# A change to a kernel

A Trainium2 kernel in Tile. Each change is traced through the code before it is run; then its result is given, and at the end why.

## The reference

~~~python
import numpy as np
def setup_inputs():
    batch, m, k, n = 16, 512, 512, 512
    return {
        "a": np.random.randn(batch, k, m).astype(np.float32),
        "b": np.random.randn(batch, n, k).astype(np.float32),
    }
def reference(a: np.ndarray, b: np.ndarray) -> np.ndarray:
    return np.matmul(a.transpose(0, 2, 1), b.transpose(0, 2, 1)).astype(np.float32)
import numpy as _np_drawn
_drawn = setup_inputs
def setup_inputs():
    _np_drawn.random.seed(27415084)
    return _drawn()
~~~

## The kernel

This version passes the check below.

~~~python
from contextlib import ExitStack
import concourse.bass as bass
import concourse.tile as tile
from concourse import bass_utils, mybir
from concourse.masks import make_identity
from concourse._compat import with_exitstack
@with_exitstack
def kernel_body(
    ctx: ExitStack,
    tc: tile.TileContext,
    a: bass.AP,
    b: bass.AP,
    out: bass.AP,
):
    nc = tc.nc
    P = 128
    B, K, M = a.shape
    _, N, _ = b.shape
    KO = K // P
    KJ = KO // 2
    MO = M // P
    NR = 2 * N // P
    assert B % 2 == 0 and B > 8
    f32 = mybir.dt.float32
    cdt = mybir.dt.bfloat16
    a_v = a.rearrange("b (ki ko) m -> b ki ko m", ko=KO)
    b_v = b.rearrange("(p g) (ni r) k -> p (g ni) r k", g=2, r=NR)
    out_v = out.rearrange("b (mi mo) n -> b mi mo n", mo=MO)
    LOADS = 4
    PAIRS = 3
    OUTS = 5
    LAG = 3
    TAIL = 3
    H = B // 2
    STORED = H - (H - OUTS) + 1
    stored = tc.alloc_semaphore("stored")
    all_stored = nc.sync.alloc_register("all_stored")
    with tc.tile_critical():
        sb = lambda name, shape, dt: ctx.enter_context(nc.sbuf_tensor(name, shape, dt))
        ps = lambda name, shape, dt: ctx.enter_context(nc.psum_tensor(name, shape, dt))
        sem = tc.alloc_semaphore
        a_sb = [sb(f"a_sb{s}", [P, KO, M], f32) for s in range(LOADS)]
        b_sb = [sb(f"b_sb{s}", [P, NR, K], f32) for s in range(PAIRS)]
        o_sb = [sb(f"o_sb{s}", [P, 2, MO, N], f32) for s in range(OUTS)]
        a_bf = [sb(f"a_bf{s}", [P, KO, M], cdt) for s in range(2)]
        b_bf = sb("b_bf", [P, NR, K], cdt)
        bt_sb = [sb(f"bt_sb{s}", [P, KJ, N], f32) for s in range(2)]
        identity = sb("identity", [P, P], f32)
        bt_ps = ps("bt_ps", [P, KJ, NR, P], f32)
        o_ps = [ps(f"o_ps{s}", [P, MO // 2, N], f32) for s in range(2)]
        a_in = [sem(f"a_in{s}") for s in range(LOADS)]
        b_in = [sem(f"b_in{s}") for s in range(PAIRS)]
        o_out = [sem(f"o_out{s}") for s in range(OUTS)]
        turned = sem("turned")
        summed = sem("summed")
        last_go = sem("last_go")
        half_go = sem("half_go")
        id_go = sem("id_go")
        bc_go = sem("bc_go")
        bt_go = sem("bt_go")
        ac_go = sem("ac_go")
        od_go = sem("od_go")
        oa_go = sem("oa_go")
        def store(eng, j, part=slice(0, 2)):
            eng.dma_start(
                out_v[2 * j + part.start:2 * j + part.stop].rearrange("b p mo n -> p b mo n"),
                o_sb[j % OUTS][:, part],
            ).then_inc(o_out[j % OUTS] if j + OUTS < H else stored, 16)
        def run_sp(sp):
            for i in range(B):
                for p in ([0] if i == 0 else [(i + 1) // 2] if i % 2 and i + 1 < B else []):
                    if p >= PAIRS:
                        sp.wait_ge(turned, p - PAIRS + 1)
                    sp.dma_start(b_sb[p % PAIRS][:], b_v[p]).then_inc(b_in[p % PAIRS], 16)
                s, use = i % LOADS, i // LOADS
                if use:
                    sp.wait_ge(summed, MO * (i - LOADS) + 1)
                if i % 2 == 0 and i // 2 >= OUTS:
                    sp.wait_ge(o_out[i // 2 % OUTS], 16 * (i // 2 // OUTS))
                sp.dma_start(a_sb[s][:], a_v[i]).then_inc(a_in[s], 16)
            for j in range(H - TAIL, H - 1):
                sp.wait_ge(summed, MO * (2 * j + 2) + 3)
                store(sp, j)
            sp.wait_ge(summed, MO * (B - 1) + 1)
            sp.wait_ge(half_go, 1)
            store(sp, H - 1, slice(0, 1))
            sp.wait_ge(last_go, 3)
            store(sp, H - 1, slice(1, 2))
            sp.reg_mov(all_stored, 16 * STORED)
        def run_pool(pool):
            pool.sem_inc(od_go, 1)
            pool.sem_inc(oa_go, 1)
            pool.memset(identity[:], 0.0).then_inc(id_go, 1)
            pool.wait_ge(id_go, 1)
            pool.affine_select(
                out=identity[:],
                in_=identity[:],
                compare_op=mybir.AluOpType.not_equal,
                fill=1.0,
                base=0,
                pattern=[[-1, P]],
                channel_multiplier=1,
            ).then_inc(id_go, 1)
        def cast_a(act, i):
            s = i % LOADS
            act.wait_ge(a_in[s], 16 * (i // LOADS + 1))
            act.copy(a_bf[i % 2][:], a_sb[s][:]).then_inc(ac_go, 1)
        def copy_out(eng, i, rm, go):
            q = rm if isinstance(rm, int) else rm.stop - 1
            eng.wait_ge(summed, MO * i + q + 1)
            copy = eng.copy if eng is nc.scalar else eng.tensor_copy
            h = q // 2
            p = rm - 2 * h if isinstance(rm, int) else slice(None)
            copy(o_sb[i // 2 % OUTS][:, i % 2, rm, :], o_ps[h][:, p, :]).then_inc(go, 1)
        def run_dve(dve):
            def cast_b(p, h):
                n = 3 if h and p + 1 == H else 1
                r = slice(h * NR // 2, (h + 1) * NR // 2)
                dve.wait_ge(b_in[p % PAIRS], 16 * (p // PAIRS + 1))
                dve.tensor_copy(b_bf[:, r, :], b_sb[p % PAIRS][:, r, :]).then_inc(bc_go, n)
            def turn(p, g):
                if g == 0:
                    dve.wait_ge(turned, p + 1)
                dve.tensor_copy(
                    bt_sb[g][:].rearrange("p j (ni r) -> p j ni r", r=NR),
                    bt_ps[:].rearrange("p j r (g ni) -> p g j ni r", g=2)[:, g],
                ).then_inc(bt_go, 1)
            cast_b(0, 0)
            cast_b(0, 1)
            turn(0, 0)
            for p in range(H):
                if p + 1 < H:
                    cast_b(p + 1, 0)
                copy_out(dve, 2 * p, slice(0, 2), od_go)
                turn(p, 1)
                if p + 1 < H:
                    cast_b(p + 1, 1)
                    copy_out(dve, 2 * p + 1, slice(0, 2), od_go)
                    turn(p + 1, 0)
            copy_out(dve, B - 1, slice(0, 2), last_go)
        def run_act(act):
            cast_a(act, 0)
            for i in range(B - 1):
                cast_a(act, i + 1)
                copy_out(act, i, slice(2, 4), oa_go)
                j, odd = divmod(i - LAG, 2)
                if odd and 0 <= j < H - TAIL:
                    store(act, j)
            act.drain().then_inc(half_go, 1)
            copy_out(act, B - 1, 2, last_go)
            copy_out(act, B - 1, 3, last_go)
        def run_pe(pe):
            def take(s, n=1):
                pe.wait_ge(s, n).then_inc(s, -n)
            def turn(h):
                take(bc_go)
                w = b_bf[:].bitcast(f32).rearrange("p r (pk j) -> p r j pk", j=KJ)
                for j in range(KJ):
                    for r in range(h * NR // 2, (h + 1) * NR // 2):
                        last = pe.transpose(bt_ps[:, j, r, :], w[:, r, j, :], identity[:])
                if h:
                    last.then_inc(turned, 1)
            def half(x, h):
                a_r = a_bf[x][:].rearrange("p rk (pm rm) -> p rk rm pm", rm=MO)
                bt_h = bt_sb[x][:].bitcast(cdt).rearrange("p j (n h) -> p j h n", h=2)
                if h == 0:
                    if x == 0:
                        take(bt_go)
                    take(ac_go)
                take((od_go, oa_go)[h])
                for q in range(2):
                    for rk in range(KO):
                        last = pe.matmul(
                            o_ps[h][:, q, :],
                            a_r[:, rk, 2 * h + q, :],
                            bt_h[:, rk // 2, rk % 2, :],
                            start=(rk == 0),
                            stop=(rk == KO - 1),
                        )
                    last.then_inc(summed, 1)
            pe.wait_ge(id_go, 2)
            turn(0)
            turn(1)
            with pe.Fori(0, H) as _i:
                half(0, 0)
                half(0, 1)
                take(bt_go)
                turn(0)
                half(1, 0)
                turn(1)
                half(1, 1)
        run_sp(nc.sync)
        run_pool(nc.gpsimd)
        run_dve(nc.vector)
        run_act(nc.scalar)
        run_pe(nc.tensor)
    nc.sync.wait_ge(stored, nc.sync.snap(all_stored))
_INS = ['a', 'b']
_OUTS = [((16, 512, 512), 'float32')]
def kernel(**inputs):
    import numpy as _np
    import concourse.bacc as _bacc
    import concourse.tile as _tile
    from concourse import mybir as _mybir
    from concourse.bass_utils import run_bass_kernel_spmd as _run
    nc = _bacc.Bacc("TRN2", target_bir_lowering=False, num_devices=1)
    arrays, args = {}, []
    for name in _INS:
        a = _np.ascontiguousarray(inputs[name])
        if a.dtype.kind in "iu":
            a = a.astype(_np.int64)
        arrays[f"in_{name}_dram"] = a
        args.append(nc.dram_tensor(f"in_{name}_dram", a.shape, _mybir.dt.from_np(a.dtype), kind="ExternalInput").ap())
    for i, (shape, dtype) in enumerate(_OUTS):
        dt = _mybir.dt.from_np(_np.dtype(dtype))
        args.append(nc.dram_tensor(f"out_{i}_dram", shape, dt, kind="ExternalOutput").ap())
    with _tile.TileContext(nc) as tc:
        kernel_body(tc, *args)
    r = _run(nc, [arrays], core_ids=[0])
    got = tuple(r.results[0][f"out_{i}_dram"] for i in range(len(_OUTS)))
    return got[0]
~~~

## The check

Each version is built for the chip and then run in the instruction-level simulator with its race detector on. The run must end, and the outputs must be finite and agree with the reference within bounds. A version can fail by a data race, a semaphore race, a deadlock, NaN or inf, wrong values, a read of memory that it has not written, or a refusal by the build. The simulator fills memory that was never written with NaN and refuses most reads of bytes that still belong to an earlier tile. Tile gives a tile its slot at its first write; tiles of one tag take their slots in the order in which the code first writes them, while other ready work may be reordered; a deadlock over slots is found when the kernel is built.

## Change 1, to the kernel above

~~~diff
--- before.py
+++ after.py
@@ -71,7 +71,10 @@
                 for p in ([0] if i == 0 else [(i + 1) // 2] if i % 2 and i + 1 < B else []):
                     if p >= PAIRS:
                         sp.wait_ge(turned, p - PAIRS + 1)
-                    sp.dma_start(b_sb[p % PAIRS][:], b_v[p]).then_inc(b_in[p % PAIRS], 16)
+                    for r in (slice(0, NR // 2), slice(NR // 2, NR)) if p == 0 else (slice(0, NR),):
+                        sp.dma_start(
+                            b_sb[p % PAIRS][:, r, :], b_v[p][:, r, :]
+                        ).then_inc(b_in[p % PAIRS], 16)
                 s, use = i % LOADS, i // LOADS
                 if use:
                     sp.wait_ge(summed, MO * (i - LOADS) + 1)
@@ -116,7 +119,7 @@
             def cast_b(p, h):
                 n = 3 if h and p + 1 == H else 1
                 r = slice(h * NR // 2, (h + 1) * NR // 2)
-                dve.wait_ge(b_in[p % PAIRS], 16 * (p // PAIRS + 1))
+                dve.wait_ge(b_in[p % PAIRS], 16 * (p // PAIRS + 1 + (p % PAIRS == 0 and (p > 0 or h))))
                 dve.tensor_copy(b_bf[:, r, :], b_sb[p % PAIRS][:, r, :]).then_inc(bc_go, n)
             def turn(p, g):
                 if g == 0:
~~~

### Trace

1. Diff, hunk by hunk.
   - Hunk 1 (`run_sp`): for p = 0 the load of `b_sb[0]` becomes two DMAs, rows r 0:4 and 4:8, each `.then_inc(b_in[0], 16)`. Other p keep one DMA, written with slice 0:8.
   - Hunk 2 (`cast_b`): the wait value on `b_in[p % PAIRS]` gains one unit of 16 when `p % PAIRS == 0 and (p > 0 or h)`.

2. Shapes of the new operands. NR = 2*512/128 = 8. `b_v[p]` is [128, 8, 512] with (g ni) = 2*64 merged, since the g step 512*512 equals 64 steps of 8*512. `b_v[0][:, 0:4, :]` and `b_sb[0][:, 0:4, :]` are both [128, 4, 512] f32. Each partition receives a contiguous 8 KiB run. The two halves cover rows 0..7 once, with no overlap. Partitions come from dim 0, so both are legal on the SP queue. Space is unchanged.

3. Wait values against totals on `b_in[0]`. Pairs p = 0, 3, 6 use this slot. Increments: p = 0 gives 16 + 16 = 32, p = 3 brings it to 48, p = 6 to 64. Waits: (0,0) has `True and (False or 0)` = 0, so 16*(0+1+0) = 16. (0,1) gives 16*(0+1+1) = 32. (3,0) and (3,1) give 16*(1+1+True) = 48. (6,0) and (6,1) give 16*(2+1+1) = 64. All totals are reachable and the last is exact.

4. Waits on the other slots. For p = 1, 4, 7 on `b_in[1]` the extra term is False, giving 16, 32, 48 against one DMA each. For p = 2, 5 on `b_in[2]` it gives 16, 32. These match the increments, so the change brings no deadlock.

5. Reuse of slot 0. The p = 3 load is issued at i = 5 after `sp.wait_ge(turned, 1)`. `turned` reaches 1 after PE `turn(1)` for pair 0, which took `bc_go` from both casts, and `cast_b(0, 1)` follows the wait for 32. Both p = 0 DMAs have therefore landed before the p = 3 load begins. Its 48 can only be met with all three complete. The p = 6 load at i = 11 waits `turned >= 4`, after pair 3's casts. Those later waits each have one meaning.

6. Does the wait for 16 in `cast_b(0, 0)` prove that rows 0:4 landed? SP issues the two p = 0 DMAs one directly after the other; no wait lies between them in the inner `for r` loop. Both add to `b_in[0]`. Each has 128 partitions outermost on both sides, so each uses 16 SDMA engines and each engine posts its own +1. The Trainium skill's DMA page, under "Why a DMA increments its semaphore by 16 and not by 1", states that with two DMAs in flight on one semaphore the later one's early engine completions can fill the count. For example, 15 engines done with the first DMA plus one engine done with the second gives 16 while one engine's 8 partitions of rows 0:4 are missing.

7. Could issue order on the one SP queue close this? The same page says completion is not FIFO per issuing engine, and that nothing orders DMAs across the 16 engines. Descriptor order holds only within a single engine's ring, so the mixed count in step 6 remains possible. The `dve.wait_ge(b_in[0], 16)` can be met by different increments.

8. Does anything else hold `cast_b(0, 0)` back? It is the first instruction of `run_dve`, preceded only by that wait. The read `b_sb[0][:, 0:4, :]` is ordered with the first DMA's write by this wait alone. The wait for 32 comes afterwards, in `cast_b(0, 1)`, and protects only rows 4:8. A stale read would also be a data race on rows 0:4, but it follows from the ambiguous wait.

9. Do other semaphores already have the same shape? `a_in[s]`: load i + 4 waits `summed >= MO*i + 1`, which needs the cast of load i, so one DMA is in flight. `b_in` outside p = 0 is gated by `turned`. `o_out`: store j + OUTS needs copies into the slot that depend on the a load which SP gates with `o_out`. `stored` takes several DMAs together, but its one wait is for the full 16*STORED = 96: j = 3..6 give 4 stores and j = 7 gives 2, so 6*16 = 96. A full total cannot be met by a subset. The partial wait for 16 on `b_in[0]` is the only one with two DMAs pending.

10. Weighing. Shapes, totals and reuse are sound, and values in a run that lands the DMAs in order would be right. The unordered pair of increments on `b_in[0]` exists on every schedule, at the very start, and the race detector watches for a wait that different increments can meet. The data race on rows 0:4 is the secondary reading. The forecast is a semaphore race, with some chance that the detector treats same-queue DMAs as ordered and the version passes.

Verdict before the run: it fails with a semaphore race (chance of passing: 10 in 100).

### Result

The version failed with a semaphore race.

~~~text
SemaphoreRace: DVE (I-120) waits for semaphore $105 b_in0 >= 16, which can be met by SP (I-57) (incremented it to 16) and also by SP (I-58) (incremented it to 32): on hardware the wait may pass after either.
~~~

## Trying a fix

Step 6 found this fault: `b_in0` is reached at 16 by SP I-57 and at 32 by SP I-58, both in flight while DVE I-120 waits for 16. The first half-load needs a semaphore of its own; the second can keep `b_in[0]`.

~~~diff
--- before.py
+++ after.py
@@ -51,4 +51,5 @@
         a_in = [sem(f"a_in{s}") for s in range(LOADS)]
         b_in = [sem(f"b_in{s}") for s in range(PAIRS)]
+        b_top = sem("b_top")
         o_out = [sem(f"o_out{s}") for s in range(OUTS)]
         turned = sem("turned")
@@ -75,5 +76,5 @@
                         sp.dma_start(
                             b_sb[p % PAIRS][:, r, :], b_v[p][:, r, :]
-                        ).then_inc(b_in[p % PAIRS], 16)
+                        ).then_inc(b_top if p == 0 and r.start == 0 else b_in[p % PAIRS], 16)
                 s, use = i % LOADS, i // LOADS
                 if use:
@@ -120,5 +121,5 @@
                 n = 3 if h and p + 1 == H else 1
                 r = slice(h * NR // 2, (h + 1) * NR // 2)
-                dve.wait_ge(b_in[p % PAIRS], 16 * (p // PAIRS + 1 + (p % PAIRS == 0 and (p > 0 or h))))
+                dve.wait_ge(b_in[p % PAIRS] if p or h else b_top, 16 * (p // PAIRS + 1))
                 dve.tensor_copy(b_bf[:, r, :], b_sb[p % PAIRS][:, r, :]).then_inc(bc_go, n)
             def turn(p, g):
~~~

`b_top` receives one DMA, so its wait for 16 has one meaning. `b_in[0]` receives 16, 32 and 48 from pairs 0, 3 and 6, matching the restored formula; the load of pair 3 still waits for `turned`, which follows both casts of pair 0, so neither half is overwritten early. The new risks are one more semaphore and a wrong count; the counts check out, and a second hidden fault is unlikely. Chance of passing: 94 in 100.

The patched version passed the check.

The run confirms the patch: the check passes, though the patched version was not run on a chip. It cures the fault, since `b_top` receives one DMA and its wait asks for that DMA's whole count. No ordering is added: `cast_b(0, 0)` may still start before rows 4:8 land, as the change intended. The price is one more semaphore.

## Why change 1 failed

The deciding rule is on the Trainium skill's DMA page: a DMA's engines finish independently, so a count below the total of all DMAs in flight on one semaphore does not tell which of them has landed. Before the change pair 0 was loaded by one DMA, and the wait for 16 asked for its full count. The page reports stale partitions observed on trn2 from this arithmetic. This kernel was not run on one.

The trace in hindsight. Step 6 decided it, and step 7 rightly denied that queue order helps. One statement in step 9 is false: "`b_in` outside p = 0 is gated by `turned`". The code waits on `turned` only `if p >= PAIRS`, so the loads for p = 1 and p = 2 have no such gate. They are safe because each is the first DMA on its own semaphore, and the next there, p = 4 or p = 5, is gated. The conclusion of step 9 stands. The result settles the doubt in step 10: the checker does not treat the increments of these two same-queue DMAs as ordered.

To carry over. When several DMAs can be in flight on one semaphore, whether or not they are parts of one load, check that a wait on it asks for the full total of them all; a wait for the first share does not prove that the first DMA has landed. A later DMA need not be counted when it is ordered after the wait, or after the completion of the DMAs that the wait counts. To wait for one part alone while the others are in flight, give that part its own semaphore.
